# A change to a kernel

A Trainium2 kernel in Tile. Each change is traced through the code before it is run; then its result is given, and at the end why.

## The inputs

From the reference program:

~~~python
D_MODEL = 1024
BATCH = 1
SEQ = 1024
DEPTH = 1
PLE_DIM = 256
GLA_HEADS = 4
GLA_DK = D_MODEL // 2 // GLA_HEADS
GLA_DV = D_MODEL // GLA_HEADS
GLA_GATE_RANK = 16
GLA_GATE_TEMP = 16.0
GLA_CHUNK = 64
DSA_HEADS = 16
DSA_HEAD_DIM = D_MODEL // DSA_HEADS
DSA_LATENT = 128
IDX_HEADS = 8
IDX_DIM = 64
TOPK_MAX = 256
Q_BLOCK = 128
D_FF = 2816
CONV_W = 3
LN_EPS = 1e-5
DEEPNORM_ALPHA = (2.0 * DEPTH) ** 0.25
DEEPNORM_BETA = (8.0 * DEPTH) ** -0.25
SPLIT_SIZES = (
    GLA_HEADS * GLA_DK,
    GLA_HEADS * GLA_DK,
    GLA_HEADS * GLA_DV,
    GLA_HEADS * GLA_DV,
    GLA_GATE_RANK,
    DSA_HEADS * DSA_LATENT,
    DSA_LATENT,
    IDX_HEADS * IDX_DIM,
    IDX_DIM,
    IDX_HEADS,
    2 * D_MODEL,
)
IN_COLS = sum(SPLIT_SIZES)
kernel_name = 'hybrid_gla_dsa_convffn_block'
_first_inputs = setup_inputs
_narrow_inputs = setup_inputs
~~~

The reference program's inputs, by name, type and shape:

~~~text
x: float32 [1, 1024, 1024]
p: float32 [1, 1, 1024, 256]
w_in: float32 [1, 1024, 7896]
w_gla_gate_up: float32 [1, 16, 512]
b_gla_gate: float32 [1, 512]
g_gla_norm: float32 [1, 1024]
w_gla_proj: float32 [1, 1024, 1024]
g_ckv_norm: float32 [1, 128]
w_uv: float32 [1, 16, 128, 64]
w_dsa_proj: float32 [1, 1024, 1024]
w_out: float32 [1, 1024, 1024]
ln1_g: float32 [1, 1024]
ln1_b: float32 [1, 1024]
w_up: float32 [1, 1024, 5632]
conv_w: float32 [1, 3, 5632]
conv_b: float32 [1, 5632]
w_down: float32 [1, 2816, 1024]
ln2_g: float32 [1, 1024]
ln2_b: float32 [1, 1024]
w_ple: float32 [1, 256, 1024]
w_ple_gate: float32 [1, 1024, 1024]
ln3_g: float32 [1, 1024]
ln3_b: float32 [1, 1024]
~~~

## The kernel

This version passes the check below. Parts that the changes do not touch are left out, as marked.

~~~python
from contextlib import ExitStack
import concourse.bass as bass
import concourse.tile as tile
from concourse import mybir
from concourse.masks import make_identity
from concourse._compat import with_exitstack
F32 = mybir.dt.float32
F32R = mybir.dt.float32r
F16 = mybir.dt.float16
BF16 = mybir.dt.bfloat16
AF = mybir.ActivationFunctionType
ALU = mybir.AluOpType
PSUM = bass.MemoryType.PSUM
DRAM = bass.MemoryType.DRAM
P = 128
L = 1024
D = 1024
NT = L // P
KT = D // P
HALF = 512
GH, DK, DV, RANK = 4, 128, 256, 16
DH, DC, DHD = 16, 128, 64
IH, ID = 8, 64
TOPK = 256
FF = 2816
NF = FF // P
EPS = 1e-5
ALPHA = 2.0 ** 0.25
C_GQ, C_GK, C_GV, C_GR, C_GA = 0, 512, 1024, 2048, 3072
C_DQ, C_CKV, C_IQ, C_IK, C_IW, C_GATE = 3088, 5136, 5264, 5776, 5840, 5848
NEG = -3.0e38
TAKEN = -3.4e38
@with_exitstack
def hybrid_block(ctx: ExitStack, tc: tile.TileContext, x, p, w_in, w_gate_up, b_gate, g_gla, w_gla,
# ... lines 35 to 37 left out
    V, S, G, T = nc.vector, nc.scalar, nc.gpsimd, nc.tensor
    tap = tap or (lambda name, ap: None)
    x, p, out = x[0], p[0, 0], out[0]
    def kview(w):
        return w.rearrange("(kt p) c -> p kt c", p=P)
    win_v, wgla_v, wdsa_v, wout_v = (kview(w[0]) for w in (w_in, w_gla, w_dsa, w_out))
    wup_v, wdown_v, wpg_v = (kview(w[0]) for w in (w_up, w_down, w_ple_gate))
    def pool(name, bufs=1, space=bass.MemoryType.SB, stack=ctx, **kw):
        return stack.enter_context(tc.tile_pool(name=name, bufs=bufs, space=space, reuse_waits="tile", **kw))
# ... lines 47 to 51 left out
    dp = ctx.enter_context(tc.tile_pool(name="scratch", bufs=1, space=DRAM))
    PS = {}
    def psum_banks(stack, tag, **kw):
        for name, bufs in kw.items():
            PS[name] = pool(f"ps_{tag}_{name}", bufs, PSUM, stack)
    cw = cp.tile([P, 3, 2 * NF], F32, name="cw")
    cbias = cp.tile([P, 2 * NF], F32, name="cbias")
    ident = cp.tile([P, P], F32, name="ident")
    make_identity(nc, ident)
    mhalf = cp.tile([P, 16], F32, name="mhalf")
    G.memset(mhalf, -0.5)
    ones2 = cp.tile([P, 2], F32, name="ones2")
# ... lines 64 to 67 left out
    with tc.tile_pool(name="ps_warm", bufs=1, space=PSUM, reuse_waits="tile") as wps:
        warm = wps.tile([P, P], F32, name="warm")
        for _ in range(16):
            T.transpose(warm, ident, ident)
    def turn_tile(dst, src):
        T.transpose(dst, src, ident)
    def nm(s):
        uid[0] += 1
        return f"{s}_{uid[0]}"
    def bank(kind="mm", shape=(P, HALF)):
        return PS[kind].tile(list(shape), F32, name=nm(kind), tag=kind)
    done = {}
    def hi_of(dst, src, eng, scale=1.0):
        if eng == "A":
            S.activation(dst, src, AF.Copy, scale=scale)
        else:
            (V if eng == "V" else G).tensor_scalar(dst, src, scale, 0.0, ALU.mult, ALU.add)
    def lo_of(dst, src, hi, eng):
        done["GV"[eng != "G"]] = (G if eng == "G" else V).tensor_tensor(out=dst, in0=src, in1=hi.bitcast(F32), op=ALU.subtract)
    def split(hi, lo, src, eh="A", el="V"):
        hi_of(hi, src, eh)
        lo_of(lo, src, hi, el)
    WX = {"pool": wq, "more": None, "n": 0}
    def wparts():
        if WX["more"] is None:
            return WX["pool"], 4
        WX["n"] += 1
        return (WX["pool"], 4) if WX["n"] % 6 in (1, 2, 3, 4) else (WX["more"], 2)
    def wload(view, kt0, nkt, cols, eh="A", el="G", after=None):
# ... lines 97 to 99 left out
        for k0 in range(0, nkt, per):
            nk = min(per, nkt - k0)
            raw = wp.tile([P, 1024], F32, name=nm("wr"), tag="wr", bufs=2)
            rv = raw[:, :nk * n].rearrange("p (k c) -> p k c", k=nk)
            o = 0
            with ExitStack() if after is None else tc.issue_after(after.ins):
                for a, b in cols:
                    nc.sync.dma_start(rv[:, :, o:o + b - a], view[:, kt0 + k0:kt0 + k0 + nk, a:b])
                    o += b - a
            for s0 in range(0, nk, sub):
                ns = min(sub, nk - s0)
                pl, nb = wparts()
                hi = pl.tile([P, 512], F32R, name=nm("wh"), tag="wh", bufs=nb)
                lo = pl.tile([P, 512], F32R, name=nm("wl"), tag="wl", bufs=nb)
                split(hi[:, :ns * n], lo[:, :ns * n], raw[:, s0 * n:(s0 + ns) * n], eh, el[len(out_) % len(el)])
                out_.append((hi[:, :ns * n].rearrange("p (k c) -> p k c", k=ns),
                             lo[:, :ns * n].rearrange("p (k c) -> p k c", k=ns), k0 + s0))
        return out_
    def each_k(units):
        for wh, wl, k0 in units:
            for k in range(wh.shape[1]):
                yield wh[:, k], wl[:, k], k0 + k
    def big(pls, tag):
        return [(pl.tile([P, KT, HALF], F32R, name=nm(tag + "h"), tag=tag),
                 pl.tile([P, KT, HALF], F32R, name=nm(tag + "l"), tag=tag)) for pl in pls]
    def mm(ps, l, r, start, stop, more=False):
        T.matmul(ps, lhsT=l, rhs=r, start=start, stop=stop, skip_group_check=more)
    def mm3(ps, l, r, start, stop, more=False):
        mm(ps, l[0], r[0], start, False, more)
        mm(ps, l[0], r[1], False, False, more)
        mm(ps, l[1], r[0], False, stop, more)
    def sums(out, a, b, op, eng="V"):
        (G if eng == "G" else V).tensor_tensor(out=out, in0=a, in1=b, op=op)
    def left_operands(a11, a12, a21, a22, put, e="VVVV"):
        return [lambda: put(0, a11),
                lambda: sums(a11, a11, a21, ALU.subtract, e[0]),
                lambda: put(5, a22),
                lambda: sums(a21, a21, a22, ALU.add, e[1]),
                lambda: sums(a22, a22, a11, ALU.subtract, e[2]),
                lambda: put(1, a22),
                lambda: put(2, a21),
                lambda: put(3, a11),
                lambda: put(4, a12),
                lambda: sums(a12, a12, a22, ALU.subtract, e[3]),
                lambda: put(6, a12)]
    def right_operands(b11, b12, b21, b22, put, e="VVVV"):
        return [lambda: put(0, b11),
                lambda: sums(b11, b12, b11, ALU.subtract, e[0]),
                lambda: put(6, b22),
                lambda: sums(b12, b22, b12, ALU.subtract, e[1]),
                lambda: sums(b22, b22, b11, ALU.subtract, e[2]),
                lambda: put(1, b22),
                lambda: put(2, b11),
                lambda: put(3, b12),
                lambda: put(4, b21),
                lambda: sums(b21, b21, b22, ALU.subtract, e[3]),
                lambda: put(5, b21)]
    def fm_half(units, src, h, ps):
        for wh, wl, k in each_k(units):
            mm3(ps, (wh, wl), (src[h][0][:, k], src[h][1][:, k]), k == 0, k == KT - 1)
    def tok(src, t):
        h, l = src[t // 4]
        s = slice((t % 4) * P, (t % 4 + 1) * P)
        return h[:, :, s], l[:, :, s]
    def tm_tile(units, lhs, ps, nk=KT):
        for wh, wl, k in each_k(units):
            mm3(ps, (lhs[0][:, k], lhs[1][:, k]), (wh, wl), k == 0, k == nk - 1)
    def rsqrt_of(dst, src, scale, eps, n):
        G.tensor_scalar(dst, src, scale, eps, ALU.mult, ALU.add)
        G.tensor_tensor(out=dst, in0=dst, in1=mhalf[:, :n], op=ALU.pow)
    def quad(a):
        return a.rearrange("p (a b) -> p a b", b=P)
    def transpose_in(dst, t, src):
        h, l = tok(dst, t)
        for g in range(2):
            pt = bank("pt", (P, 4, P))
            for k in range(4):
                c = (g * 4 + k) * P
                turn_tile(pt[:, k], src[:, c:c + P])
            split(h[:, g * 4:g * 4 + 4], l[:, g * 4:g * 4 + 4], pt)
    def bcast_row(pl, vec, n, name, **kw):
        t = pl.tile([P, n], F32, name=name, **kw)
        nc.sync.dma_start(t, vec.unsqueeze(0).to_broadcast([P, n]))
        return t
    def run(steps):
        for f in steps:
            f()
    def merge(*streams):
        order = []
        for i, st in enumerate(streams):
            st, a, b = st if isinstance(st, tuple) else (st, 0.0, 1.0)
            for j, f in enumerate(st):
                order.append((a + (b - a) * (j + 0.5) / len(st), i, j, f))
        for _, _, _, f in sorted(order, key=lambda o: o[:3]):
            f()
    d_tg = [dp.tile([P, L], F32, name=f"d_tg{j}") for j in range(16)]
    d_oa = [dp.tile([P, L], F32, name=f"d_oa{j}") for j in range(8)]
    d_ob = [dp.tile([P, L], F32, name=f"d_ob{j}") for j in range(8)]
    d_x1 = [dp.tile([P, D], F32, name=f"d_x1{t}") for t in range(NT)]
    d_act = [dp.tile([P, 6, L], F32, name=f"d_act{c}") for c in range(4)]
    d_ma = [dp.tile([P, L], F32, name=f"d_ma{j}") for j in range(8)]
    def load_fm_half(pl, tag, src, g):
        dst = tuple(pl.tile([P, KT, HALF], F32R, name=nm(tag + x), tag=tag) for x in "hl")
        for k in range(0, KT, 2):
            raw = wp.tile([P, 1024], F32, name=nm("wr"), tag="wr", bufs=2)
            for i in range(2):
                nc.sync.dma_start(raw[:, i * HALF:(i + 1) * HALF], src[k + i][:, g * HALF:(g + 1) * HALF])
            rv = raw.rearrange("p (k c) -> p k c", k=2)
            split(dst[0][:, k:k + 2], dst[1][:, k:k + 2], rv, "A", "VG"[k // 2 % 2])
        return dst
    def load_fm(pl, tag, src):
        return [load_fm_half(pl, tag, src, g) for g in range(2)]
    oa = []
    def ya_steps(j, g):
        st = {}
        def part(k0):
            def f():
                if k0 == 0:
                    ya_weights(j)
                    st["ps"] = bank()
                    st["tg"] = YA["pool"].tile([P, HALF], F32, name=nm("ya"), tag="ya", bufs=YA["bufs"])
                    nc.sync.dma_start(st["tg"], d_tg[j][:, g * HALF:(g + 1) * HALF])
                for wh, wl, k in each_k(YW[j]):
                    if k0 <= k < k0 + 2:
                        mm3(st["ps"], (wh, wl), (oa[g][0][:, k], oa[g][1][:, k]), k == 0, k == KT - 1)
                if k0 == KT - 2:
                    V.scalar_tensor_tensor(st["tg"], st["tg"], 1.0, st["ps"], ALU.add, ALU.mult)
                    nc.sync.dma_start(d_ma[j][:, g * HALF:(g + 1) * HALF], st["tg"])
            return f
        return [part(k0) for k0 in range(0, KT, 2)]
    YW, YA = {}, {}
    def ya_weights(j):
        if j not in YW:
            YW[j] = wload(wgla_v, 0, KT, [(j * P, (j + 1) * P)], "A", "G")
    ya_order = [(0, 0), (1, 0), (0, 1), (1, 1)] + [(j, g) for j in range(2, 8) for g in range(2)]
    yas = ExitStack()
    xT = big(apool, "A")
    with ExitStack() as mix:
        mp = pool("mix", stack=mix)
        cTh = mp.tile([P, L], F32R, name="cTh")
        cTl = mp.tile([P, L], F32R, name="cTl")
        sp = mix.enter_context(ExitStack())
        scp = pool("score", stack=sp)
        score = [scp.tile([P, (t + 1) * P], F32, name=f"score{t}") for t in range(NT)]
        seg1 = mix.enter_context(ExitStack())
        psum_banks(seg1, "a", mm=4, pt=2, sm=2)
        WX["more"] = pool("wmore", stack=seg1)
        gatep = pool("gates", 2, stack=seg1)
        gaS = gatep.tile([64 + RANK, L], F32R, name="gaS", bufs=1)
        wgS = gatep.tile([64 + RANK, GH * DK], F32R, name="wgS", bufs=1)
        reset = gatep.tile([P, HALF // 2], F32, name="reset", bufs=1)
# ... lines 251 to 256 left out
        def gate_steps(j):
            st = {}
            def part(g, k0):
                def f():
                    if g == 0 and k0 == 0:
                        st["w"] = wload(win_v, 0, KT, [(C_GATE + j * P, C_GATE + (j + 1) * P)], "G", "G")
                    if k0 == 0:
                        st["ps"] = bank()
                    for wh, wl, k in each_k(st["w"]):
                        if k0 <= k < k0 + 4:
                            mm3(st["ps"], (wh, wl), (xT[g][0][:, k], xT[g][1][:, k]), k == 0, k == KT - 1)
                    if k0 == 4:
                        tg = gatep.tile([P, HALF], F32, name=nm("tg"), tag="tg")
                        S.activation(tg, st["ps"], AF.Tanh, scale=0.5)
                        nc.sync.dma_start(d_tg[j][:, g * HALF:(g + 1) * HALF], tg)
                return f
            return [part(g, k0) for g in range(2) for k0 in (0, 4)]
        def gates(lo, hi):
            return [f for j in range(lo, hi) for f in gate_steps(j)]
        def value_scales():
            wn = wp.tile([P, 1024], F32, name=nm("wr"), tag="wr", bufs=2)
# ... lines 278 to 288 left out
        uscale, uback = (mp.tile([P, DH], F32, name=n) for n in ("uscale", "uback"))
        with ExitStack() as c1:
# ... lines 291 to 293 left out
            NM = DC + RANK + IH + ID
            ms = ip.tile([P, NT, NM + ID], F32, name="ms")
            ssq = ip.tile([P, NT], F32, name="ssq")
            sqj = ip.tile([P, DC], F32, name="sqj")
            mu = None
            for t in range(NT):
                xt = xp.tile([P, D], F32, name=nm("xt"), tag="xt", bufs=2)
# ... lines 301 to 312 left out
            iw = ip.tile([P, NT, IH], F32, name="iw")
            V.tensor_scalar(iw, ms[:, :, DC + RANK:DC + RANK + IH], IH ** -0.5 * ID ** -0.5, 0.0,
                            ALU.mult, ALU.add)
            rms = ip.tile([P, NT], F32, name="rms")
            rsqrt_of(rms, ssq, 1.0 / DC, EPS, NT)
            ikh = ip.tile([P, L], F32R, name="ikh")
            ikl = ip.tile([P, L], F32R, name="ikl")
# ... lines 320 to 325 left out
            iqs = ip.tile([P, IH, L], F32R, name="iqs")
            for j in range(4):
                un = wload(win_v, 0, KT, [(C_IQ + j * P, C_IQ + (j + 1) * P)], "A", "G")
                for g in range(2):
# ... lines 330 to 335 left out
                    hi = xp.tile([P, HALF], F32R, name=nm("xh"), tag="xh", bufs=2)
# ... lines 337 to 355 left out
            def score_step(t, h):
                W = (t + 1) * P
# ... lines 358 to 360 left out
                def f():
                    q = iqs[:, h, t * P:(t + 1) * P]
                    for c in range(nch):
                        s = slice(c * cw, (c + 1) * cw)
                        ps = bank("sm" if (t + h) % 2 else "pt")
                        mm(ps[:, :cw], q, ikh[:, s], True, False)
                        mm(ps[:, :cw], q, ikl[:, s], False, True)
                        rl = xp.tile([P, HALF], F32, name=nm("rl"), tag="rl")
                        S.activation(rl[:, :cw], ps[:, :cw], AF.Relu)
                        if h == 0:
                            V.tensor_scalar(sc[:, s], rl[:, :cw], iw[:, t, h:h + 1], 0.0, ALU.mult, ALU.add)
                        else:
                            V.scalar_tensor_tensor(sc[:, s], rl[:, :cw], iw[:, t, h:h + 1], sc[:, s],
                                                   ALU.mult, ALU.add)
                    if h == IH - 1:
                        G.affine_select(sc[:, t * P:], sc[:, t * P:], pattern=[[-1, P]], compare_op=ALU.is_ge,
                                        fill=NEG, base=0, channel_multiplier=1)
                        tap(f"score{t}", sc)
                return f
            raw = wp.tile([P, 1024], F32, name=nm("wr"), tag="wr", bufs=2)
# ... lines 381 to 385 left out
            bg = gatep.tile([P, GH], F32, name="bg", bufs=1)
# ... lines 387 to 392 left out
        with ExitStack() as c2:
            hp = pool("gla", stack=c2)
            at = [hp.tile([P, 4, P], F32, name=f"at{i}") for i in range(2)]
# ... lines 396 to 398 left out
            def c64(a):
                return a.rearrange("p (c k) -> p c k", k=64)
            def tck(a):
                return a.rearrange("p (t c k) -> p t c k", c=2, k=64)
            def decay(h):
                z = hp.tile([P, L], F32, name=nm("z"), tag="z")
                b = hp.tile([P, L], F32, name=nm("b"), tag="b")
# ... lines 406 to 418 left out
                dec = hp.tile([P, NT, 2], F32, name=nm("dec"), tag="dec", bufs=2)
                S.activation(dec, tck(b)[:, :, :, 63], AF.Exp, scale=I16)
                dec2 = hp.tile([P, NT], F32, name=nm("dec2"), tag="dec2", bufs=2)
                V.tensor_tensor(out=dec2, in0=dec[:, :, 0], in1=dec[:, :, 1], op=ALU.mult)
                e1 = hp.tile([P, L], F32, name=nm("E"), tag="E", bufs=2)
                S.activation(e1, b, AF.Exp, scale=I16)
                e2 = hp.tile([P, L], F32, name=nm("E"), tag="E", bufs=2)
# ... lines 426 to 430 left out
            def project(h, dec, e1, e2, e3):
                qx, kx, v, sg = [], [], [], []
                uq = wload(win_v, 0, KT, [(C_GQ + h * DK, C_GQ + (h + 1) * DK)], "G", "G")
                for g in range(2):
# ... lines 435 to 437 left out
                    q = hp.tile([P, 4, 3, 64], F32, name=nm("qx"), tag="qx", bufs=3)
# ... lines 439 to 445 left out
                for g in range(2):
# ... lines 447 to 449 left out
                    k = hp.tile([P, 4, 5, 64], F32, name=nm("kx"), tag="kx", bufs=3)
# ... lines 451 to 458 left out
                for g in range(2):
                    vt = hp.tile([P, 4, DV], F32, name=nm("v"), tag="v", bufs=3)
# ... lines 461 to 466 left out
                gg = hp.tile([P, DV], F32, name=nm("gg"), tag="gg")
# ... lines 468 to 470 left out
                for g in range(2):
                    st = hp.tile([P, 4, DV], F32, name=nm("sg"), tag="sg", bufs=2)
# ... lines 473 to 482 left out
            def flat(a):
                return a.rearrange("p a b -> p (a b)")
            def core(h, dec2, qx, kx, v, sg):
                ssq = hp.tile([P, NT], F32, name=nm("gssq"), tag="gssq", bufs=2)
                rst = hp.tile([P, NT], F32, name=nm("grst"), tag="grst", bufs=2)
                prev = None
                for g in range(2):
# ... lines 490 to 503 left out
                    kt = hp.tile([P, 4, P], F32, name=nm("kt"), tag="kt", bufs=1)
                    S.activation(kt, pk, AF.Copy)
                    for i2 in range(2):
                        po = bank("sm", (P, 2, DV))
                        for i in range(2):
# ... lines 509 to 513 left out
                            if t < NT - 1:
                                pv = bank("pt")
                                mm(pv[:, :DV], kt[:, ti], v[g][:, ti], True, True)
                                st = hp.tile([P, DV], F32, name=nm("st"), tag="st", bufs=2)
# ... lines 518 to 524 left out
                        of = hp.tile([P, 2, DV], F32, name=nm("of"), tag="of", bufs=2)
# ... lines 526 to 549 left out
        mask = [kp.tile([P, (t + 1) * P], BF16, name=f"mask{t}") for t in range(NT)]
        for t in range(2):
            V.tensor_copy(mask[t], score[t])
        for pair in ((7, 6), (5, 4), (3, 2)):
            for r in range(TOPK // 8):
                for i, t in enumerate(pair):
                    m8 = mp.tile([P, 8], F32, name=nm("m8"), tag=f"m8_{i}", bufs=1)
# ... lines 557 to 564 left out
        with ExitStack() as c3:
# ... lines 566 to 568 left out
            SC = DC ** -0.5
            PSC = 2.0 ** 15
            U, Q, QW, O, PB, AV = {}, {}, {}, {}, {}, {}
            turned = [None]
            def up_weights(j):
                def f():
                    raw, uvh, uvl = (tp.tile([P, 4 * DHD], F32R if i else F32, name=nm("uv"), tag=f"uv{i}")
                                     for i in range(3))
                    rv = raw.rearrange("p (h d) -> p h d", h=4)
                    nc.sync.dma_start(rv, w_uv[0, 4 * j:4 * j + 4].rearrange("h c d -> c h d"))
                    G.tensor_tensor(out=rv, in0=rv, in1=uscale[:, 4 * j:4 * j + 4].unsqueeze(2).to_broadcast([P, 4, DHD]),
                                    op=ALU.mult)
                    split(uvh, uvl, raw, "G", "G")
                    U[j] = [uvh, uvl]
                return f
            def up_value_steps(j):
                def one(s2):
                    def f():
                        ps = bank(shape=(P, 2, 256))
                        for i in range(2):
                            s = slice((s2 * 2 + i) * P, (s2 * 2 + i + 1) * P)
                            mm3(ps[:, i], (cTh[:, s], cTl[:, s]), U[j][:2], True, True)
                        pv = ps.rearrange("p a (h d) -> p (a h) d", h=4)
                        ut = tp.tile([P, 2, 4, 2, DHD], F16, name=nm("u"), tag="u", bufs=5)
                        U[j].append(ut)
                        u = ut.rearrange("p a h x d -> p (a h) x d")
                        S.activation(u[:, :, 0], pv, AF.Copy)
                        V.tensor_tensor(out=u[:, :, 1], in0=pv, in1=u[:, :, 0], op=ALU.subtract)
                    return f
                return [one(s2) for s2 in range(4)]
            def proj_weights(h):
                def f():
                    QW[h] = wload(win_v, 0, KT, [(C_DQ + h * DC, C_DQ + (h + 1) * DC)], "G", "G", turned[0])
                return f
            def proj_steps(h, g):
                st = {}
                def part(k0):
                    def f():
                        if k0 == 0:
                            Q[h, g] = tuple(tp.tile([P, HALF], F32R, name=nm("q"), tag=f"q{i}", bufs=2)
                                            for i in range(2))
                            st["ps"] = bank()
                        for wh, wl, k in each_k(QW[h]):
                            if k0 <= k < k0 + 2:
                                mm3(st["ps"], (wh, wl), (xT[g][0][:, k], xT[g][1][:, k]), k == 0, k == KT - 1)
                        if k0 == KT - 2:
                            split(*Q[h, g], st["ps"])
                    return f
                return [part(k) for k in range(0, KT, 2)]
            def logit_steps(h, r):
                def one(i):
                    def f():
                        if i == 0:
                            PB[h, r] = tp.tile([P, 2 * r + 2, 2, 2, P], F16, name=nm("pt"), tag=f"pt{r}")
                        t, g = 2 * r + i, r // 2
                        W = (t + 1) * P
                        nch = 1 if W <= HALF else 2
                        cw = W // nch
                        qs = slice((t - g * 4) * P, (t - g * 4 + 1) * P)
                        pb = tp.tile([P, L], F32, name=nm("pb"), tag="pb", bufs=3)
                        mx = tp.tile([P, 4], F32, name=nm("mx"), tag="mx", bufs=6)
                        for c in range(nch):
                            s = slice(c * cw, (c + 1) * cw)
                            ps = bank()
                            mm3(ps[:, :cw], (Q[h, g][0][:, qs], Q[h, g][1][:, qs]), (cTh[:, s], cTl[:, s]), True, True)
                            V.tensor_tensor_reduce(out=pb[:, s], in0=ps[:, :cw], in1=mask[t][:, s], scale=-SC,
                                                   scalar=-NEG if c == 0 else mx[:, c - 1:c],
                                                   op0=ALU.add, op1=ALU.min, accum_out=mx[:, c:c + 1])
                        S.activation(pb[:, :W], pb[:, :W], AF.Exp, bias=mx[:, nch - 1:nch], scale=-1.0,
                                     accum_out=mx[:, 3:4])
                        V.tensor_scalar(mx[:, 3:4], mx[:, 3:4], 1.0 / PSC, 0.0, ALU.mult, ALU.add)
                        V.reciprocal(mx[:, 3:4], mx[:, 3:4])
                        ab = tp.tile([P, NT, 2, P], F16, name=nm("ab"), tag="ab", bufs=5)
                        S.activation(ab[:, :t + 1, 0], quad(pb[:, :W]), AF.Copy, scale=mx[:, 3:4])
                        V.scalar_tensor_tensor(ab[:, :t + 1, 1], quad(pb[:, :W]), mx[:, 3:4], ab[:, :t + 1, 0],
                                               ALU.mult, ALU.subtract)
                        turned[0] = nc.sync.dma_start(PB[h, r][:, :t + 1, :, i].rearrange("p s x q -> p (s x) q"),
                                                      ab[:, :t + 1].rearrange("p s x k -> p (s x k)"), transpose=True)
                    return f
                return [one(i) for i in range(2)]
            def value_steps(h, r):
                def add(p):
                    def f():
                        if p == 0 and r % 2 == 0:
                            AV[h, r // 2] = bank("av", (P, 4, P))
                        tt = PB[h, r][:, 2 * p:2 * p + 2]
                        u = U[h // 4][2 + p]
                        for j in range(2):
                            i0 = 1 if p == r and j == 1 else 0
                            av = AV[h, r // 2][:, 2 * (r % 2) + i0:2 * (r % 2) + 2]
                            uj = u[:, j, h % 4].rearrange("p x d -> p (x d)")
                            first, last = p == 0 and j == 0, p == r and j == 1
                            mm(av, uj, tt[:, j, 0, i0:], first, False)
                            mm(av, uj, tt[:, j, 1, i0:], False, last)
                    return f
                def done():
                    rows = slice(DHD * (h % 2), DHD * (h % 2) + DHD)
                    g = r // 2
                    flat_o = tp.tile([P, HALF], F32, name=nm("obs"), tag="obs", bufs=2)[rows]
                    o = quad(flat_o)
                    av = AV.pop((h, g))
                    iv = uback[:, h:h + 1]
                    S.activation(o, av[DHD:], AF.Copy, scale=iv[DHD:])
                    V.scalar_tensor_tensor(o, av[:DHD], iv[:DHD], o, ALU.mult, ALU.add)
                    O[h, g] = flat_o
                return [add(p) for p in range(r + 1)] + [done] * (r % 2)
            def out_step(h, g):
                def f():
                    rows = slice(DHD * (h % 2), DHD * (h % 2) + DHD)
                    with tc.issue_after(turned[0].ins):
                        nc.sync.dma_start(d_ob[h // 2][rows, g * HALF:(g + 1) * HALF], O.pop((h, g)))
                return f
            def oa_steps(g):
                return [lambda: oa.append(load_fm_half(apool[g], "A", d_oa, g))]
# ... lines 683 to 714 left out
    with ExitStack() as c1:
# ... lines 716 to 719 left out
        for j in range(8):
            tg = gp.tile([P, L], F32, name=nm("tg"), tag="tg")
            nc.sync.dma_start(tg, d_tg[8 + j])
            ma = gp.tile([P, L], F32, name=nm("ma"), tag="ma")
# ... lines 724 to 735 left out
    RS = {}
    def open_residual(src, bufs, side="left"):
        RS["pool"] = rp = pool("resid", stack=segr, side=side)
        RS["res"] = [None] * NT
        RS["src"], RS["bufs"] = src, bufs
        RS["stats"] = [None] * NT
    def load_residual(toks):
        for t in toks:
            RS["res"][t] = RS["pool"].tile([P, D], F32, name=nm("res"), tag="res", bufs=RS["bufs"])
            nc.sync.dma_start(RS["res"][t], RS["src"][t])
# ... lines 746 to 749 left out
    def load_gb(pl, g, b):
        return [bcast_row(pl, vec[0], D, nm("gb")) for vec in (g, b)]
    def layer_norm(t, nseg, gb, eps, spread=False, cuts=1):
        r = RS["res"][t]
        mv = RS["pool"].tile([P, 4], F32, name=nm("lnmv"), tag="lnmv", bufs=4)
# ... lines 755 to 767 left out
    def tm_phase(groups, weights, matmuls, combine, finish, extra=None):
        late = []
        for gi, (toks, n, per) in enumerate(groups):
            nseg = 1024 // n
            for t in toks:
                RS["stats"][t] = RS["pool"].tile([P, 4, 6], F32, name=nm("stats"), tag="stats", bufs=4)
# ... lines 774 to 793 left out
    FOURS = [(range(4), 256, 2), (range(4, 8), 256, 1)]
# ... lines 795 to 800 left out
    XS = [bpool.tile([P, 2, 4, HALF], F32R, name=nm("xs"), tag="B") for _ in range(4)]
    with ExitStack() as c1:
        lp = pool("ln1", stack=c1)
        gb1 = load_gb(lp, ln1_g, ln1_b)
        SPREAD, XE, XA = (1, 3), ('GVGVGVG', 'GVGVGVG', 'GGGVGGG', 'VVGVVGV'), ('VVVV', 'VVVV', 'VVVV', 'VVVG')
        def x_sets(i, xf):
            if i == 0:
                XS.extend(apool[0].tile([P, 2, 4, HALF], F32R, name=nm("xs"), tag="A") for _ in range(2))
                XS.append(xpool.tile([P, 2, 4, HALF], F32R, name=nm("xs"), tag="X"))
            cs = slice(i * P, (i + 1) * P)
            def put(j, src):
                split(XS[j][:, 0, :, cs], XS[j][:, 1, :, cs], quad(src), "A", XE[i][j])
            b11, b21, b12, b22 = xf
            run(right_operands(b11, b12, b21, b22, put, XA[i]))
        xfs = {}
        def fin1(t, nseg):
# ... lines 817 to 820 left out
            for g in range(2):
                pt = bank("mm" if t >= 4 else "pt", (P, 4, P))
                xq = lp.tile([P, HALF], F32, name=nm("xq"), tag="xq", bufs=5)
# ... lines 824 to 831 left out
        def mixed(ps, rvs, *_):
            for j, rv in enumerate(rvs):
                V.scalar_tensor_tensor(rv, rv, ALPHA, ps[:, j], ALU.mult, ALU.add)
# ... lines 835 to 840 left out
    with ExitStack() as c1:
# ... lines 842 to 847 left out
        def blocks(f):
            return (NF + f, f) if f < NF - 1 else (f, NF + f)
        def w_sets(f):
            raw = []
            for c in blocks(f):
                if f % 2:
                    raw.append(rawp.tile([P, 6, 256], F32, name=nm("ar"), tag="ar", bufs=3)
                               .rearrange("p a b -> p (a b)")[:, :1024])
                else:
                    raw.append(wp.tile([P, 1024], F32, name=nm("wr"), tag="wr", bufs=2))
                nc.sync.dma_start(raw[-1].rearrange("p (k c) -> p k c", k=KT), wup_v[:, :, c * P:(c + 1) * P])
            W = []
            for _ in range(7):
                n = nset[0] % 7
                nset[0] += 1
                pl, nb = (wq, 4) if n < 4 else (fp, 3)
                W.append([pl.tile([P, 512], F32R, name=nm(x), tag=x, bufs=nb) for x in ("wh", "wl")])
            run(left_operands(raw[1][:, :512], raw[1][:, 512:], raw[0][:, :512], raw[0][:, 512:],
                              lambda j, src: split(*W[j], src, "A", (UE if f else UE0)[j]), US))
            return [[quad(t) for t in w] for w in W]
        def up(f):
            W = w_sets(f)
            st, out_ = {}, {}
            def prod(ps, j, start):
                for k in range(4):
                    mm3(ps, (W[j][0][:, k], W[j][1][:, k]), (XS[j][:, 0, k], XS[j][:, 1, k]), start and k == 0, k == 3,
                        not start)
            def plus(out, a, b):
                V.tensor_tensor(out=out, in0=a, in1=quad(b), op=ALU.add)
            def p0():
                st["A"] = bank("ch")
                prod(st["A"], 0, True)
                st["h"] = [wk.tile([P, L], F32, name=nm("h"), tag=f"h{i}", bufs=2) for i in range(2)]
                st["hv"] = [h.rearrange("p (a g q) -> p g a q", g=2, q=P) for h in st["h"]]
                S.activation(st["hv"][1][:, 0], quad(st["A"]), AF.Copy)
            def p1():
                st["B"] = bank("ch")
                prod(st["B"], 1, True)
                plus(st["hv"][0][:, 1], st["hv"][1][:, 0], st["B"])
            def p5():
                st["C"] = bank("ch")
                prod(st["C"], 5, True)
            def p2():
                st["D"] = bank("ch")
                prod(st["D"], 2, True)
            def p3():
                prod(st["B"], 3, False)
                s1, u3 = st["hv"][1][:, 0], st["hv"][1][:, 1]
                plus(u3, s1, st["B"])
                plus(s1, u3, st["C"])
                plus(u3, u3, st["D"])
            def p4():
                prod(st["A"], 4, False)
                S.activation(st["hv"][0][:, 0], quad(st["A"]), AF.Copy)
            def p6():
                prod(st["D"], 6, False)
                o = st["hv"][0][:, 1]
                plus(o, o, st["D"])
            def conv(i):
                c = blocks(f)[1 - i]
                h = st["h"][i]
                o = out_[c // NF] = wk.tile([P, L], F32, name=nm("cv"), tag="cv", bufs=3)
                S.activation(o, h, AF.Identity, bias=cbias[:, c:c + 1], scale=cw[:, 2, c:c + 1])
                for d in (1, 2):
                    V.scalar_tensor_tensor(o[:, d:], h[:, :L - d], cw[:, 2 - d, c:c + 1], o[:, d:], ALU.mult, ALU.add)
                if c < NF:
                    S.activation(o, o, AF.Silu)
            def conv1():
                conv(1)
            def conv0():
                conv(0)
                sums(out_[0], out_[0], out_[1], ALU.mult, "G")
                nc.sync.dma_start(d_act[f // 6][:, f % 6], out_[0])
            return p0, p1, p5, p2, p3, p4, conv1, p6, conv0
        late = []
        for f in range(NF):
            p0, p1, p5, p2, p3, p4, conv1, *rest = up(f)
            run([p0, p1, *late[:1], p5, *late[1:], p2, p3, p4, conv1])
            late = rest
        late[0]()
        last_conv = late[1]
    segx.close()
    sega.close()
    wpool = pool("wunits", stack=segu)
    upool = pool("units", stack=segu)
    def unit(tag="au", bufs=13):
        return (upool if tag == "au" else wpool).tile([P, 2, 768], F32R, name=nm(tag), tag=tag, bufs=bufs)
    with ExitStack() as c1:
        psum_banks(c1, "f", ch=8)
        dpl = pool("dwork", stack=c1)
        def act_sets(c, gi):
            U = [unit() for _ in range(7)]
            vw = [u.rearrange("p x (k a q) -> p x k a q", k=3, a=2) for u in U]
            acts[c, gi] = vw
            steps = []
            for a in range(2):
                raw = rawp.tile([P, 6, 256], F32, name=nm("ar"), tag="ar", bufs=3)
                t0 = (4 * gi + 2 * a) * P
                loads[0] = nc.sync.dma_start(raw, d_act[c][:, :, t0:t0 + 256])
                q = raw.rearrange("p (h k) (g q) -> p h g k q", h=2, g=2)
                def put(j, src, a=a):
                    split(vw[j][:, 0, :, a], vw[j][:, 1, :, a], src, "A", AE[a][j])
                steps.append(left_operands(q[:, 0, 0], q[:, 1, 0], q[:, 0, 1], q[:, 1, 1], put, SE))
            return [lambda x=x, y=y: (x(), y()) for x, y in zip(*steps)]
        def wd_sets(c, cb):
            raw = rawp.tile([P, 6, 2, 256], F32, name=nm("dr"), tag="dr")
            for i in range(2):
                nc.sync.dma_start(raw[:, :, i], wdown_v[:, 6 * c:6 * c + 6, i * HALF + cb * 256:i * HALF + cb * 256 + 256])
            q = raw.rearrange("p (h k) g c -> p h g k c", h=2)
            U = [unit("wu", 7) for _ in range(7)]
            vw = [u.rearrange("p x (k c) -> p x k c", k=3) for u in U]
            ws[c, cb] = vw
            return right_operands(q[:, 0, 0], q[:, 0, 1], q[:, 1, 0], q[:, 1, 1],
                                  lambda j, src: split(vw[j][:, 0], vw[j][:, 1], src, "A", BE[j]), TE)
        AE, BE, SE, TE = ('VGVGVGV', 'GVGVGVG'), 'VVGVVGV', 'VVGV', 'VVGV'
        def down(act, W, c, cb, gi):
            A, B, Dk = (bank("ch", (P, 2, 256)) for _ in range(3))
            cols = [slice(i * HALF + cb * 256, i * HALF + cb * 256 + 256) for i in range(2)]
            def prod(ps, j, start):
                for a in range(2):
                    for k in range(3):
                        for n, (x, y) in enumerate(((0, 0), (0, 1), (1, 0))):
                            mm(ps[:, a], act[j][:, x, k, a], W[j][:, y, k], start and a == k == n == 0,
                               k == n == 2, True)
            def tmp():
                return dpl.tile([P, 2, 256], F32, name=nm("um"), tag="um", bufs=4)
            prod(A, 0, True)
            s1 = tmp()
            S.activation(s1, A, AF.Copy)
            prod(B, 1, True)
            u2 = tmp()
            sums(u2, s1, B, ALU.add)
            prod(Dk, 2, True)
            prod(B, 3, False)
            u3 = tmp()
            sums(u3, s1, B, ALU.add)
            sums(u3, u3, Dk, ALU.add)
            prod(A, 4, False)
            prod(B, 5, False)
            prod(Dk, 6, False)
            sums(s1, s1, B, ALU.add)
            sums(u2, u2, Dk, ALU.add)
            for g, i, src, e in ((1, 1, u3, "V"), (0, 0, A, "V"), (1, 0, s1, "V"), (0, 1, u2, "V")):
                rv = resv[:, gi, :, g, cols[i]]
                if c == 0:
                    V.scalar_tensor_tensor(rv, rv, ALPHA, src, ALU.mult, ALU.add)
                else:
                    sums(rv, rv, src, ALU.add, e)
        loads = [None]
        todo = [(c, cb, gi) for c in range(3) for cb in range(2) for gi in range(2)]
        acts, ws = {}, {}
        def prepare(c, cb, gi):
            merge(*([wd_sets(c, cb)] if gi == 0 else []), *([act_sets(c, gi)] if cb == 0 else []))
        prepare(*todo[0])
        with tc.issue_after(done["V"].ins):
# ... lines 1003 to 1005 left out
        res_all = RS["pool"].tile([P, NT, D], F32, name="res_all")
        RS["res"] = [res_all[:, t] for t in range(NT)]
        resv = res_all.rearrange("p (n a g) d -> p n a g d", n=2, g=2)
        for i, (c, cb, gi) in enumerate(todo):
            if i + 1 < len(todo):
# ... lines 1011 to 1015 left out
            down(acts[c, gi], ws[c, cb], c, cb, gi)
    def act_plain(i):
        raw = wp.tile([P, 1024], F32, name=nm("wr"), tag="wr", bufs=2)
        with tc.issue_after(loads[0].ins):
            nc.sync.dma_start(raw.rearrange("p (k t) -> p k t", k=4), d_act[3][:, :4, i * 256:(i + 1) * 256])
        U = [unit() for _ in range(2)]
        for n, u in enumerate(U):
            split(u[:, 0, :512], u[:, 1, :512], raw[:, n * 512:(n + 1) * 512], "A", "VG"[n])
        return [u[:, :, :512].rearrange("p x (k t) -> p x k t", k=2) for u in U]
    last = [act_plain(i) for i in range(4)]
    seg5 = ExitStack()
    psum_banks(seg5, "e", mm=6, pt=2)
    f0, f1 = NF - 4, NF
    wq = WX["pool"] = pool("wparts2", stack=seg5)
    x2T = {}
    with ExitStack():
        ar = [rawp.tile([P, 6, 256], F32, name=f"ar{i}", tag="ar", bufs=3) for i in range(3)]
        flat = [q.rearrange("p a b -> p (a b)") for q in ar]
        gb2 = [flat[i][:, :D] for i in range(2)]
        for q, v in zip(gb2, (ln2_g, ln2_b)):
            nc.sync.dma_start(q, v[0].unsqueeze(0).to_broadcast([P, D]))
        PL = {}
        def ple_prep():
            pT = PL["p"] = [[unit("wu", 7)[:, :, :HALF] for _ in range(2)] for _ in range(2)]
            for g in range(2):
                raw = flat[2][:, :D]
                pin = raw.rearrange("p (t c) -> p t c", t=4)
                nc.sync.dma_start(pin, p[g * HALF:(g + 1) * HALF].rearrange("(t p) c -> p t c", p=P))
                for k in range(2):
                    pt = bank("pt", (P, 4, P))
                    for i in range(4):
                        turn_tile(pt[:, i], pin[:, i, k * P:(k + 1) * P])
                    split(quad(pT[k][g][:, 0]), quad(pT[k][g][:, 1]), pt)
        def ple_weights():
            units = [unit("wu", 7) for _ in range(3)]
            wpl = PL["w"] = [[units[n // 3][:, :, n % 3 * 256:n % 3 * 256 + 256] for n in range(4 * k, 4 * k + 4)]
                             for k in range(2)]
            for k in range(2):
                raw = wp.tile([P, 1024], F32, name=nm("wr"), tag="wr", bufs=2)
                nc.sync.dma_start(raw, w_ple[0, k * P:(k + 1) * P, :])
                for h in range(4):
                    split(wpl[k][h][:, 0], wpl[k][h][:, 1], raw[:, h * 256:(h + 1) * 256], "A", "VG"[h % 2])
        def fin2(t, nseg):
            layer_norm(t, nseg, gb2, EPS, t % 2 == 1)
# ... lines 1060 to 1063 left out
            for g in range(2):
# ... lines 1065 to 1069 left out
                while k < g * 4 + 4:
                    n = min(3 - k % 3, g * 4 + 4 - k)
                    u = x2T[i][k // 3][:, :, k % 3:k % 3 + n, j * P:(j + 1) * P]
                    split(u[:, 0], u[:, 1], pt[:, k - g * 4:k - g * 4 + n])
                    k += n
        def last_down(un, t, ps):
            c = slice(t % 2 * P, t % 2 * P + P)
            for wh, wl, k in each_k(un):
                a = last[t // 2][k // 2][:, :, k % 2, c]
                mm3(ps, (a[:, 0], a[:, 1]), (wh, wl), k == 0, k == f1 - f0 - 1)
        def ple_gate(un, t, ps):
            c = slice(t % 2 * P, t % 2 * P + P)
            for wh, wl, k in each_k(un):
                a = x2T[t // 2][k // 3][:, :, k % 3, c]
                mm3(ps, (a[:, 0], a[:, 1]), (wh, wl), k == 0, k == KT - 1)
        tm_phase(FOURS, lambda c, *e: wload(wdown_v, f0, f1 - f0, [c], *e), last_down,
                 lambda ps, rvs, *_: [sums(rv, rv, ps[:, j], ALU.add) for j, rv in enumerate(rvs)], fin2, (ple_prep, ple_weights))
    with ExitStack():
        dr = rawp.tile([P, 3, D], F32, name="dr3", tag="dr")
        gb3 = [dr[:, 0], dr[:, 1]]
        for q, v in zip(gb3, (ln3_g, ln3_b)):
            nc.sync.dma_start(q, v[0].unsqueeze(0).to_broadcast([P, D]))
        thb = dr[:, 2].rearrange("p (a c) -> p a c", a=2)
        pT, wpl = PL["p"], PL["w"]
        slot = [0]
        def ple_combine(ps, rvs, t, per, cols):
            n = cols[1] - cols[0]
            pw = bank(shape=(P, per, n))
# ... lines 1098 to 1108 left out
        def fin3(t, nseg):
            for a, b in layer_norm(t, nseg, gb3, 4.0 * EPS, cuts=1 + (t == NT - 1)):
                nc.sync.dma_start(out[t * P:(t + 1) * P, a:b], RS["res"][t][:, a:b])
# ... lines 1112 to 1117 left out
_INS = ['x', 'p', 'w_in', 'w_gla_gate_up', 'b_gla_gate', 'g_gla_norm', 'w_gla_proj', 'g_ckv_norm', 'w_uv',
        'w_dsa_proj', 'w_out', 'ln1_g', 'ln1_b', 'w_up', 'conv_w', 'conv_b', 'w_down', 'ln2_g', 'ln2_b',
        'w_ple', 'w_ple_gate', 'ln3_g', 'ln3_b']
_OUTS = [((1, 1024, 1024), 'float32')]
def kernel(**inputs):
# ... lines 1123 to 1129 left out
    for name in _INS:
        a = _np.ascontiguousarray(inputs[name])
        arrays[f"in_{name}_dram"] = a
        args.append(nc.dram_tensor(f"in_{name}_dram", a.shape, _mybir.dt.from_np(a.dtype), kind="ExternalInput").ap())
    for i, (shape, dtype) in enumerate(_OUTS):
        dt = _mybir.dt.from_np(_np.dtype(dtype))
        args.append(nc.dram_tensor(f"out_{i}_dram", shape, dt, kind="ExternalOutput").ap())
# ... lines 1137 to 1142 left out
~~~

## The check

Each version is built for the chip and then run in the instruction-level simulator with its race detector on. The run must end, and the outputs must be finite and agree with the reference within bounds. A version can fail by a data race, a semaphore race, a deadlock, NaN or inf, wrong values, a read of memory that it has not written, or a refusal by the build. The simulator fills memory that was never written with NaN and refuses most reads of bytes that still belong to an earlier tile. Tile gives a tile its slot at its first write; tiles of one tag take their slots in the order in which the code first writes them, while other ready work may be reordered; a deadlock over slots is found when the kernel is built.

## Change 1, to the kernel above

~~~diff
--- before.py
+++ after.py
@@ -169,6 +169,23 @@
         G.tensor_tensor(out=dst, in0=dst, in1=mhalf[:, :n], op=ALU.pow)
     def quad(a):
         return a.rearrange("p (a b) -> p a b", b=P)
+    def bank_sets(b, left, put):
+        x, y, z, w, op = ("11", "21", "12", "21", ALU.add) if left else ("12", "11", "21", "12", ALU.subtract)
+        a2 = (b["21"], b["22"]) if left else (b["22"], b["12"])
+        j1, j2, j5, j6 = (3, 2, 5, 6) if left else (2, 3, 6, 5)
+        def chain():
+            s1, s3 = (bank("cx", (P, 3, P)) for _ in range(2))
+            sums(s1, b[x], b[y], ALU.subtract)
+            sums(s3, b["22"], s1, ALU.subtract)
+            put(1, s3, "V")
+            sums(b["11"], b[z], s3, ALU.subtract)
+            put(j1, s1, "V")
+        def other():
+            sums(b[w], *a2, op)
+            put(j2, b[w], "G")
+        steps = [lambda: put(0, b["11"], "G"), chain, other, lambda: put(4, b[z], "G"),
+                 lambda: put(j5, b["22"], "G"), lambda: put(j6, b["11"], "V")]
+        return steps if left else steps[:4] + steps[:3:-1]
     def transpose_in(dst, t, src):
         h, l = tok(dst, t)
         for g in range(2):
@@ -933,7 +950,7 @@
     def unit(tag="au", bufs=13):
         return (upool if tag == "au" else wpool).tile([P, 2, 768], F32R, name=nm(tag), tag=tag, bufs=bufs)
     with ExitStack() as c1:
-        psum_banks(c1, "f", ch=8)
+        psum_banks(c1, "f", ch=5, cx=3)
         dpl = pool("dwork", stack=c1)
         def act_sets(c, gi):
             U = [unit() for _ in range(7)]
@@ -945,9 +962,10 @@
                 t0 = (4 * gi + 2 * a) * P
                 loads[0] = nc.sync.dma_start(raw, d_act[c][:, :, t0:t0 + 256])
                 q = raw.rearrange("p (h k) (g q) -> p h g k q", h=2, g=2)
-                def put(j, src, a=a):
-                    split(vw[j][:, 0, :, a], vw[j][:, 1, :, a], src, "A", AE[a][j])
-                steps.append(left_operands(q[:, 0, 0], q[:, 1, 0], q[:, 0, 1], q[:, 1, 1], put, SE))
+                def put(j, src, el, a=a):
+                    split(vw[j][:, 0, :, a], vw[j][:, 1, :, a], src, "A", el)
+                steps.append(bank_sets({"11": q[:, 0, 0], "12": q[:, 1, 0], "21": q[:, 0, 1], "22": q[:, 1, 1]}, True,
+                                       put))
             return [lambda x=x, y=y: (x(), y()) for x, y in zip(*steps)]
         def wd_sets(c, cb):
             raw = rawp.tile([P, 6, 2, 256], F32, name=nm("dr"), tag="dr")
@@ -957,10 +975,15 @@
             U = [unit("wu", 7) for _ in range(7)]
             vw = [u.rearrange("p x (k c) -> p x k c", k=3) for u in U]
             ws[c, cb] = vw
-            return right_operands(q[:, 0, 0], q[:, 0, 1], q[:, 1, 0], q[:, 1, 1],
-                                  lambda j, src: split(vw[j][:, 0], vw[j][:, 1], src, "A", BE[j]), TE)
-        AE, BE, SE, TE = ('VGVGVGV', 'GVGVGVG'), 'VVGVVGV', 'VVGV', 'VVGV'
-        def down(act, W, c, cb, gi):
+            steps = []
+            for n in range(2):
+                cs = slice(n * P, (n + 1) * P)
+                def put(j, src, el, cs=cs):
+                    split(vw[j][:, 0, :, cs], vw[j][:, 1, :, cs], src, "A", el)
+                steps.append(bank_sets({"11": q[:, 0, 0, :, cs], "12": q[:, 0, 1, :, cs], "21": q[:, 1, 0, :, cs],
+                                        "22": q[:, 1, 1, :, cs]}, False, put))
+            return [lambda x=x, y=y: (x(), y()) for x, y in zip(*steps)]
+        def down(act, W, c, cb, gi, late):
             A, B, Dk = (bank("ch", (P, 2, 256)) for _ in range(3))
             cols = [slice(i * HALF + cb * 256, i * HALF + cb * 256 + 256) for i in range(2)]
             def prod(ps, j, start):
@@ -971,6 +994,12 @@
                                k == n == 2, True)
             def tmp():
                 return dpl.tile([P, 2, 256], F32, name=nm("um"), tag="um", bufs=4)
+            def onto(g, i, src):
+                rv = resv[:, gi, :, g, cols[i]]
+                if c == 0:
+                    V.scalar_tensor_tensor(rv, rv, ALPHA, src, ALU.mult, ALU.add)
+                else:
+                    sums(rv, rv, src, ALU.add)
             prod(A, 0, True)
             s1 = tmp()
             S.activation(s1, A, AF.Copy)
@@ -982,17 +1011,19 @@
             u3 = tmp()
             sums(u3, s1, B, ALU.add)
             sums(u3, u3, Dk, ALU.add)
+            if not late:
+                onto(1, 1, u3)
             prod(A, 4, False)
+            if not late:
+                onto(0, 0, A)
             prod(B, 5, False)
+            sums(s1, s1, B, ALU.add)
+            if not late:
+                onto(1, 0, s1)
             prod(Dk, 6, False)
-            sums(s1, s1, B, ALU.add)
             sums(u2, u2, Dk, ALU.add)
-            for g, i, src, e in ((1, 1, u3, "V"), (0, 0, A, "V"), (1, 0, s1, "V"), (0, 1, u2, "V")):
-                rv = resv[:, gi, :, g, cols[i]]
-                if c == 0:
-                    V.scalar_tensor_tensor(rv, rv, ALPHA, src, ALU.mult, ALU.add)
-                else:
-                    sums(rv, rv, src, ALU.add, e)
+            for g, i, src in ((1, 1, u3), (0, 0, A), (1, 0, s1))[:3 * late] + ((0, 1, u2),):
+                onto(g, i, src)
         loads = [None]
         todo = [(c, cb, gi) for c in range(3) for cb in range(2) for gi in range(2)]
         acts, ws = {}, {}
@@ -1013,7 +1044,7 @@
                 with tc.issue_after(loads[0].ins):
                     for t in range(NT):
                         nc.sync.dma_start(RS["res"][t], d_x1[t])
-            down(acts[c, gi], ws[c, cb], c, cb, gi)
+            down(acts[c, gi], ws[c, cb], c, cb, gi, i < 2)
     def act_plain(i):
         raw = wp.tile([P, 1024], F32, name=nm("wr"), tag="wr", bufs=2)
         with tc.issue_after(loads[0].ins):
~~~

### Trace

1. The hunks, in order.
 - `bank_sets(b, left, put)` is new. It takes two `cx` PSUM tiles per chain and overwrites `b["11"]` and `b[w]` in the raw SBUF tile.
 - `psum_banks(c1, "f", ch=8)` becomes `ch=5, cx=3`.
 - `act_sets` calls `bank_sets(..., True, put)`, and `put` gains `el`. The tags `ar` and `au` stay.
 - `wd_sets` splits its 256 columns into two `cs` halves. The tags `dr` and `wu` stay.
 - `AE, BE, SE, TE` go.
 - `down` gains `late` and `onto`, and moves `s1 += B` and the residual updates.
 - The call passes `i < 2`.

2. Do the left operands keep their values? The old code made put0=a11, put5=a22, put1=a22-(a11-a21), put2=a21+a22, put3=a11-a21, put4=a12, put6=a12-put1. In the new one, with left true, `s1`=11-21 and `s3`=22-s1, then `put(1, s3)`. `b["11"]` becomes 12-s3 and `put(3, s1)` follows. `other` makes 21=21+22 for put 2. Then put(4,12), put(5,22) and put(6,11) follow. 11 is overwritten only after `put(0)`, and 21 only after `s1` read it. All seven agree.

3. Do the right operands? Old: put0=b11, put6=b22, T1=b12-b11 in put2, T2=b22-T1 in put1, T3=b22-b12 in put3, put4=b21, put5=b21-T2. New: `s1`=12-11 goes to `j1`=2, `s3`=22-s1 to 1, and 11=21-s3. `other` makes 12=22-12 for `j2`=3, and put(4,21) follows. `steps[:3:-1]` of a six-item list gives indices 5 and 4: put(5,11), then put(6,22). All seven agree.

4. Shapes and closures. `raw` [P,6,256] viewed as p h g k q gives `q[:,0,0]` of [P,3,128]. `vw[j][:,0,:,a]` is [P,3,128]. On the right, `q[:,0,0,:,cs]` and `vw[j][:,0,:,cs]` are [P,3,128], for cs 0:128 and 128:256. Those halves are disjoint. `cs=cs` and `a=a` bind per trip, and `b` and `put` are locals of each `bank_sets` call.

5. Does GpSimd, or a second PSUM input, reach an illegal operand? Only `s1` and `s3` are PSUM, and both puts on them pass "V". The "G" puts take `b["11"]`, `b[w]`, `b[z]` and `b["22"]`, all in `raw`. `sums(s3, b["22"], s1)` and `sums(b["11"], b[z], s3)` each have one PSUM input. The low split has the PSUM source and the SBUF `hi`. The Trainium skill's PSUM page allows VectorE 4-byte PSUM writes and one PSUM tensor input, so these are legal. A tile is 3*128*4 = 1536 bytes, inside a 2048-byte bank. 5+3 = 8 banks.

6. Can ScalarE and VectorE collide in a `cx` bank? `put(j1, s1)` lets ScalarE read `s1` while VectorE could still read it for `s3`. The skill counts even two reads as a collision. Tile serialises two engines in the same bank of one tensor, and each tile is padded to its own bank. The suspicion is answered.

7. The `cx` slots. The zipped steps write s1_0, s3_0, s1_1, s3_1. The first three take slots 0, 1 and 2. s3_1 takes whichever first-chain tile is released, after that chain's puts 1 and `j1`, all written earlier. No later `cx` tile is needed for those puts. `put(j6, b["11"])`, the one that may wait long, reads SBUF and so holds no `cx` slot.

8. Unit slots are the tight place. `au` has 13 slots, and act(0,0) plus act(0,1) need 14. The first-write order is now 0,1,3,2,4,5,6, so the fourteenth tile is j=6 of act(0,1), needed at `prod(Dk, 6, False)` of down(1). Its slot comes from act(0,0)[0], last read by `prod(A, 0, True)` of down(2). That product therefore has to run ahead of down(1)'s last one. Does this still resolve? It needs ws(0,1)[0] in a `wu` slot freed by down(1) prod 0, and a `ch` bank.

9. The banks for it. down(0) takes A,B,Dk in 0,1,2, and down(1) takes A,B in 3,4. Dk of down(1) waits for a bank of down(0). down(0) has all its units and ends with its `onto` calls, which need the residual load traced before it. So Dk(1) gets a bank and two more come free. A of down(2) takes one while down(1) holds three: four of five. prod 0 of down(2) runs, act(0,0)[0] is released, j=6 is written, and down(1) finishes. No cycle.

10. Does a chain waiting for `wu` block this? The ws(0,1) chain is traced at i=1. Its put 0 comes before its `cx` tiles. Its puts 1 and 2 wait for down(1) prods 1 and 2, which need act(0,1)[1] and [2], written earlier, and for Dk the bank of step 9. The act(0,1) chain took `cx` earlier still, at i=0. At i=3, `merge` interleaves ws(1,0) and act(1,0): the ws chain may hold `cx` until down(3) prod 2, but down(3) uses act(0,1) and ws(0,1), both ready by then. act(1,0) gets six slots from act(0,0)[1..6] and its last from act(0,1)[0] at down(3) prod 0. For i=5 and 6 the pattern of step 8 repeats with `late` false, which frees A sooner. The right-hand write order 0..6 matches the release order.

11. `down` itself. For i=0 and 1, `3 * late` is 3, so all four updates run at the end as before. For i=2..11 the slice is empty and the first three run early. `u3` is complete before `onto(1,1,u3)`. A is read after `prod(A, 4, False)`. `s1 += B` follows `prod(B, 5, False)`. `u2 += Dk` follows `prod(Dk, 6, False)`. The intermediate reads of B and Dk keep their places. Each `rv` is scaled by ALPHA only at c=0, its first visit.

12. The `um` tag: down(1)'s `u2` waits for a tile of down(0), whose last readers are earlier VectorE work. `done["V"]` is now put 6 of a=1, written before `issue_after` uses it. Lines 1003 to 1005 and 1011 to 1015 are left out and are not judged.

13. Weighing: values, shapes and engines all agree. The riskiest access is the fourteenth `au` tile with only five `ch` banks. It closes with `prod(A, 0, True)` of down(2) finding a fourth bank. A slot cycle would be the fault if one were missed. The forecast is a pass.

Verdict before the run: it passes the check (chance of passing: 85 in 100).

### Result

The version passed the check. It also gave the right result on a Trainium2 chip.

## Why change 1 passed

A near version deadlocked:

~~~text
DeadlockException: Deadlock detected!
Tile dr_2809_16550 (needed by I-16551, InstDMACopy from kernel.py::974) is waiting for a slot of tag 'dr' of pool 'raws' (bufs=1); all of that tag's slots are held by dr_2752_16225.
Tile ar_2794_16354 (needed by I-16355, InstDMACopy from kernel.py::964) is waiting for a slot of tag 'ar' of pool 'raws' (bufs=3); all of that tag's slots are held by ar_2767_16242, ar_2768_16244, ar_2793_16352.
Tile cx_2772_16260 (needed by I-16261, InstTensorTensor from kernel.py::132) is waiting for a slot of tag 'cx' of pool 'ps_f_cx' (bufs=3); all of that tag's slots are held by cx_2769_16254, cx_2770_16256, cx_2771_16258.
[cut]
~~~

From that version to this one (the hunks that bear on the fault; 2 others are left out):

~~~diff
--- before.py
+++ after.py
@@ -170,22 +170,21 @@
     def quad(a):
         return a.rearrange("p (a b) -> p a b", b=P)
-    def bank_sets(b, e, put, lo_raw, lo_bank):
-        st = {}
-        def comb(name, x, y, op):
-            def f():
-                st[name] = bank("cx", (P, 3, P))
-                sums(st[name], st.get(x, b.get(x)), st.get(y, b.get(y)), op)
-            return f
-        def out(j, name):
-            return lambda: put(j, st.get(name, b.get(name)), lo_bank if name in st else lo_raw)
-        if e == "L":
-            return [out(0, "11"), comb("S1", "11", "21", ALU.subtract), out(5, "22"),
-                    comb("S2", "21", "22", ALU.add), comb("S3", "22", "S1", ALU.subtract),
-                    out(1, "S3"), out(2, "S2"), out(3, "S1"), out(4, "12"),
-                    comb("S4", "12", "S3", ALU.subtract), out(6, "S4")]
-        return [out(0, "11"), comb("S1", "12", "11", ALU.subtract), out(6, "22"),
-                comb("S2", "22", "12", ALU.subtract), comb("S3", "22", "S1", ALU.subtract),
-                out(1, "S3"), out(2, "S1"), out(3, "S2"), out(4, "21"),
-                comb("S4", "21", "S3", ALU.subtract), out(5, "S4")]
+    def bank_sets(b, left, put):
+        x, y, z, w, op = ("11", "21", "12", "21", ALU.add) if left else ("12", "11", "21", "12", ALU.subtract)
+        a2 = (b["21"], b["22"]) if left else (b["22"], b["12"])
+        j1, j2, j5, j6 = (3, 2, 5, 6) if left else (2, 3, 6, 5)
+        def chain():
+            s1, s3 = (bank("cx", (P, 3, P)) for _ in range(2))
+            sums(s1, b[x], b[y], ALU.subtract)
+            sums(s3, b["22"], s1, ALU.subtract)
+            put(1, s3, "V")
+            sums(b["11"], b[z], s3, ALU.subtract)
+            put(j1, s1, "V")
+        def other():
+            sums(b[w], *a2, op)
+            put(j2, b[w], "G")
+        steps = [lambda: put(0, b["11"], "G"), chain, other, lambda: put(4, b[z], "G"),
+                 lambda: put(j5, b["22"], "G"), lambda: put(j6, b["11"], "V")]
+        return steps if left else steps[:4] + steps[:3:-1]
     def transpose_in(dst, t, src):
         h, l = tok(dst, t)
~~~

The place most easily broken is `cx=3`: at `prepare(*todo[0])`, `merge` interleaves the weight and activation streams, and each zipped step runs two halves. `chain` keeps it right. It creates `s1` and `s3` together and issues `put(1, s3, "V")`, the write of `b["11"]` and `put(j1, s1, "V")` before any other chain asks for a bank. `(x(), y())` runs one whole chain, then the next. At most two banks are needed before the earlier ones have all their readers written. The other two sums go into `b["11"]` and `b[w]`, in SBUF.

The near version made each sum its own step and bank. After the two `out(0, ...)` steps, the weight stream's `comb("S1", ...)` takes two banks and the activation stream's asks for two more. The message shows exactly this: cx_2769, cx_2770 and cx_2771 are held, and cx_2772 waits on an `InstTensorTensor`. An `S1` is released only after `S3` is formed and `S1` is put, and every `S3` needs a further `cx` bank, first written after cx_2772. The `ar` and `dr` waits follow from this. That tiles of one tag take slots in first-write order comes from the checker's rules, and the message names the tiles that hold the slots; that a slot returns after its last reader is Tile's release of a tile, which neither of them states.

The trace in hindsight. The forecast was right. Step 7 decided it: the fourth `cx` tile reuses a bank whose readers are "all written earlier". Step 7 counted only one stream's four tiles; the merge of both streams comes only in step 10, and there for i=3; the near version ran out at the first merge, in `prepare(*todo[0])`, at the fourth `S1`. Steps 8 to 10 lean on left-out lines for when `prepare` is called at each `i`. The result settles their open doubt: 13 `au` slots for 14 units and five `ch` banks do build, and the moved residual updates keep the values.

To carry over. When a change moves intermediate sums into a small slot tag, list the first writes in the order in which merged and zipped steps issue them, and check that, whenever all of the tag's slots are held, at least one held tile has readers that all need no further tile of the same tag.
